# A change to a kernel

A Trainium2 kernel in raw Bass. Each change is traced through the code before it is run; then its result is given, and at the end why.

## The inputs

From the reference program:

~~~python
D_MODEL = 1024
BATCH = 1
SEQ = 256
DEPTH = 1
N_MOD = 6
EPS = 1e-6
GM_CHUNK = 128
GM_HEAD = 128
GM_GROUPS = D_MODEL // GM_HEAD
GM_WIDTH = GM_GROUPS * GM_HEAD
SSM_INNER = 2 * D_MODEL
SSM_HEAD_DIM = 64
SSM_HEADS = SSM_INNER // SSM_HEAD_DIM
SSM_GROUPS = 8
SSM_STATE = 128
SSM_CONV = 4
SSM_CHUNK = 128
CONV_DIM = SSM_INNER + 2 * SSM_GROUPS * SSM_STATE
D_FF = 4 * D_MODEL
IN_SIZES = (GM_WIDTH, GM_WIDTH, SSM_INNER, CONV_DIM, SSM_HEADS, D_MODEL, D_MODEL)
IN_WIDTH = sum(IN_SIZES)
MOBA_HEAD_DIM = 64
MOBA_HEADS = (D_MODEL // 2) // MOBA_HEAD_DIM
MOBA_WIDTH = MOBA_HEADS * MOBA_HEAD_DIM
MOBA_BLOCK = 256
MOBA_TOPK = 3
Q_BLOCK = 128
GLA_HEADS = 4
GLA_VAL_DIM = (D_MODEL // 2) // GLA_HEADS
GLA_KEY_DIM = GLA_VAL_DIM // 2
GLA_VWIDTH = GLA_HEADS * GLA_VAL_DIM
GLA_KWIDTH = GLA_HEADS * GLA_KEY_DIM
GLA_GATE_RANK = 16
GLA_GATE_TAU = 16.0
GLA_CHUNK = 64
MIX_WIDTH = MOBA_WIDTH + GLA_VWIDTH
D_FF_2 = 256 * ((8 * D_MODEL // 3 + 255) // 256)
CONV_WIDTH = 3
def setup_inputs(seed=0):
    out = dict(first_inputs(seed))
    for name, value in second_inputs(seed + 1).items():
        if name != "x":
            out[name + "_2"] = value
    return out
def setup_inputs(seed=0):
    import zlib
    import numpy as np
    out = dict(_drawn_inputs(seed))
    spreads = {}
    factors = {'gm_norm_w': 8.0,
     'gm_bs': 3.605,
     'conv_b': 8.0,
     'd_skip': 5.008,
     'ssm_norm_w': 4.883,
     'attn_norm_g_2': 3.033,
     'b_gate_2': 2.853,
     'gla_norm_g_2': 6.55,
     'ffn_norm_g_2': 3.97,
     'conv_b_2': 4.075,
     'final_norm_g_2': 2.848}
    for name, (base, spread) in spreads.items():
        noise = np.random.default_rng([zlib.crc32(name.encode()), seed]).standard_normal(out[name].shape)
        drawn = base * np.exp(spread * noise) if base else spread * noise
        out[name] = jnp.asarray(drawn.astype(out[name].dtype))
    for name, factor in factors.items():
        out[name] = (out[name] * factor).astype(out[name].dtype)
    return out
~~~

## The kernel

This version passes the check below. Parts that the changes do not touch are left out, as marked.

~~~python
from contextlib import ExitStack, contextmanager
import concourse.bass as bass
from concourse import mybir
ALU = mybir.AluOpType
ACT = mybir.ActivationFunctionType
AX_X = mybir.AxisListType.X
F32 = mybir.dt.float32
F32R = mybir.dt.float32r
U32 = mybir.dt.uint32
P = 128
T = 256
TT = T // P
D = 1024
KT = D // P
EPS = 1e-6
NT = 4
SLOTS = 4
# ... lines 18 to 23 left out
GLA_HEADS = 4
# ... lines 25 to 30 left out
COL, NCOLS = {}, 0
# ... lines 32 to 36 left out
GROUP, _g = {}, 0
for _name, _c, _n in STAGES:
    GROUP[_name] = _g
    _g += _c * _n
MOD_FIRST = 4
MOD_SPARE = 2
# ... lines 43 to 45 left out
EVAC_XBC, EVAC_ZG, EVAC_FF1, EVAC_IN2, EVAC_UP = 4, 12, 20, 28, 34
RES_OUT, RES_FF2, RES_OUT2, RES_DOWN = 0, 8, 16, 24
N_READY = 6
UNITS = 6
# ... lines 50 to 76 left out
def two_blocks(nc, panels, x_t, cols_d, square_d, ws_t, bs_rows, wdt_d, wglr_d, wgu_d, rope_d, levels_d, neg_d, out):
    with ExitStack() as ctx:
        def at(name, kb, shape, dt=F32):
            return nc.alloc_sbuf_tensor_at(name, [P] + shape, dt, offset=16896 + int(kb * 1024))
        def sem(name):
            return ctx.enter_context(nc.semaphore(name))
# ... lines 83 to 85 left out
        spare = at("spare", 16, [MOD_SPARE, SLOTS, 1024])
# ... lines 87 to 90 left out
        zg = at("zg", 104, [32, T])
# ... lines 92 to 101 left out
        conv_acc = at("conv_acc", 152, [2, NT, T])
        conv_in = at("conv_in", 160, [2, NT, T + 3])
# ... lines 104 to 131 left out
        og2 = at("og2", 123, [GLA_HEADS, T])
# ... lines 133 to 146 left out
        ones = at("ones", 180.25, [P])
# ... lines 148 to 151 left out
        silu_c = at("silu_c", 182.5, [8])
        eps = at("eps", 182.625, [1])
        zero8 = at("zero8", 182.6875, [8])
# ... lines 155 to 164 left out
        wglr_hi = at("wglr_hi", 192.5, [KT, 16], F32R)
        wglr_lo = at("wglr_lo", 193.5, [KT, 16], F32R)
# ... lines 167 to 172 stand in the diff
        small = at("small", 204.5, [96])
        exp_a = at("exp_a", 205, [HEADS])
        junk = at("junk", 205.25, [16])
        taps_sb = at("taps_sb", 205.5, [20])
        upto, after, ident, turn = (square[:, i, :] for i in range(4))
        proj_ps = ctx.enter_context(nc.psum_tensor("proj_ps", [P, 2, NT * T], F32))
        aux = ctx.enter_context(nc.psum_tensor("aux", [P, 4, 512], F32))
        landed = [sem(f"landed_{s}") for s in range(SLOTS)]
        spare_in = [sem(f"spare_in_{n}") for n in range(MOD_SPARE * SLOTS)]
# ... lines 182 to 184 left out
        evac_act = sem("evac_act")
        evac_dve = sem("evac_dve")
        names = {
# ... lines 188 to 194 stand in the diff
            "convolution": "conv_pool conv_done xbc_done",
            "SSD": "stg_ok upto_ok xw_ok cin_ok t_mm cb_mm seg_mm cum_mm st_mm y_mm xdt_ok cbm_ok m_ok y_ok "
# ... lines 197 to 200 left out
            "GLA": "wglr_hi_ok wglr_ok glr_mm glr_ok gate_mm gx_abs gx_exp gx_u gx_ln g_log lev_d lev_e lev_x lev_mm lev_ok "
                   "og_mm og_sq og_ms og_rt og_diag og_row gla_f gla_h gla_ok",
# ... lines 203 to 207 left out
        S = {n: sem(n) for line in names.values() for n in line.split()}
        def col(name, k=0, n=1):
            return cols[:, COL[name] + k:COL[name] + k + n]
# ... lines 211 to 214 left out
        def _(sp):
# ... lines 216 to 218 left out
            for s in range(SLOTS):
                sp.dma_start(spare[:, 0, s, :], panels[SLOTS + s]).then_inc(spare_in[s], 16)
            sp.dma_start(xres[:], x_t).then_inc(S["x_in"], 16)
            for s in range(SLOTS):
                sp.dma_start(spare[:, 1, s, :], panels[2 * SLOTS + s]).then_inc(spare_in[SLOTS + s], 16)
# ... lines 224 to 237 left out
        def flat(ap):
            return ap.rearrange("p a b -> p (a b)")
        @block.gpsimd
        def _(pool):
# ... lines 242 to 247 stand in the diff
            pool.wait_ge(S["early_in"], 32)
            pool.wait_ge(S["sgu_in"], 32)
            nc.gpsimd.affine_select(out=wst[:], in_=wst[:], pattern=[[0, GROUPS_SGU], [1, P]], base=0,
                                    channel_multiplier=-1, compare_op=ALU.is_ge, fill=0.0).then_inc(S["ws_masked"], 1)
            def two_taps(dst, src, taps, scale, bias, conv_t, done):
                nc.gpsimd.tensor_scalar(out=dst, in0=src[:, taps - 1:taps - 1 + T], scalar1=scale(taps - 1), scalar2=bias,
                                        op0=ALU.mult, op1=ALU.add)
                step(nc.gpsimd.tensor_scalar(out=conv_t, in0=src[:, taps - 2:taps - 2 + T], scalar1=scale(taps - 2),
                                             scalar2=0.0, op0=ALU.mult, op1=ALU.add))
                nc.gpsimd.tensor_tensor(out=dst, in0=dst, in1=conv_t, op=ALU.add).then_inc(done, 1)
            def chunk_taps(c, name, taps):
                for at_col, where, width in ((0, name + "_w", NT * taps), (16, name + "_b", NT)):
                    src = cols[:, bass.ds(c * width + COL[where], width)] if not isinstance(c, int) else col(where, c * width, width)
                    settle(pool)
# ... lines 262 to 273 stand in the diff
            conv_chunk(0, 0)
# ... lines 275 to 281 stand in the diff
                nc.gpsimd.tensor_copy(stg[:, par, 0:2], xbc[:, bass.ds(g * 2, 2), :])
                nc.gpsimd.tensor_copy(stg[:, par, 2:3], xbc[:, bass.ds(g + 16, 1), :])
# ... lines 284 to 295 left out
                                        in1=spread(dts[:, 2, 0, bass.ds(g * HPG, HPG)], 2, 64),
                                        op=ALU.mult).then_inc(S["xw_ok"], 1)
# ... lines 298 to 307 stand in the diff
            ssd_side(7, 1)
            pool.wait_ge(S["late_in"], 80)
            q_all = flat(gqk[:, 0:2])
            k_all = flat(gqk[:, 2:4])
# ... lines 312 to 320 left out
            for w, x in enumerate((q_sb, k_sb)):
                pool.wait_ge(evac_act, EVAC_IN2 + 2 + w)
                nc.gpsimd.tensor_tensor(out=rope_c[:, w], in0=x[:], in1=spread(rope_sb[:, 0], 1, NT), op=ALU.mult
                                        ).then_inc(S["cos_ok"], 1)
            def fconv_chunk(c, par):
                pool.wait_ge(evac_act, EVAC_UP + c + 1)
# ... lines 327 to 337 left out
        def _(act):
            def split_hi(g, s, rg=None):
                rg = landed_group(g) if rg is None else rg
                act.wait_ge(landed[s], rg * 16 + 16)
                need(act, used, g * SLOTS + (s + 1 - SLOTS))
                nc.scalar.copy(w_hi[:, s, :], raw[:, s, :]).then_inc(hi_done, 1)
            def split_all(g, rg=None):
                for s in range(SLOTS):
                    split_hi(g, s, rg)
            def evac(dst, g, par, func=ACT.Copy):
# ... lines 348 to 350 left out
                src = proj_ps[:, par].rearrange("p (n t) -> p n t", n=dst.shape[1])
                if func == ACT.Copy:
                    return nc.scalar.copy(dst, src).then_inc(evac_act, 1)
                return nc.scalar.activation(dst, src, func).then_inc(evac_act, 1)
            def squares(j, res=None, weight=None):
                for k in range(4 * j, 4 * j + 4):
# ... lines 357 to 359 left out
                    if weight:
                        nc.scalar.activation(tmp_a[:, k], xres[:, k], ACT.Square, scale=weight(k)).then_inc(S["sqw_done"], 1)
            def root(n, src=None):
                if src is None:
                    act.wait_ge(S["ms_mm"], n + 1)
                nc.scalar.activation(stat[:, 0], aux[:, 2, 0:TT] if src is None else src, ACT.Sqrt, bias=eps[:]
                                     ).then_inc(S["rt_done"], 1)
            def norm_hi(a, shift, beside):
                for k in range(KT):
                    act.wait_ge(S["nrm_t"], KT * a + k + 1)
                    nc.scalar.activation(act_hi[:, k], tmp_a[:, k], ACT.Identity, bias=shift(k)).then_inc(S["nrm_hi"], 1)
                    beside(k)
# ... lines 372 to 379 stand in the diff
            act.wait_ge(S["ready"], N_READY)
            root(0)
            act.wait_ge(S["early_in"], 32)
            nc.scalar.copy(wdt_hi[:], wdt[:]).then_inc(S["wdt_hi_ok"], 1)
            norm_hi(0, lambda k: modc[:, k:k + 1], lambda k: split_hi(0, k // 2) if k % 2 else None)
            for j in range(2):
                split_all(GROUP["v"] + j + 1)
                evac(v_sb[:, :, 512 * j:512 * j + 512], GROUP["v"] + j, j, ACT.Gelu_apprx_tanh)
            act.wait_ge(evac_act, 2)
            for t in range(TT):
                nc.scalar.activation(flat(tmp_b[:, 4 * t:4 * t + 4]), v_sb[:, t], ACT.Square,
                                     accum_out=small[:, t:t + 1]).then_inc(S["v_ss"], 1)
            act.wait_ge(S["v_ss"], 2)
            nc.scalar.activation(small[:, 2:4], small[:, 0:2], ACT.Sqrt, bias=eps[:], scale=1.0 / D).then_inc(S["v_rt"], 1)
            for s in range(SLOTS):
                split_hi(GROUP["u"] + 1, s)
                if s == 0:
                    act.wait_ge(S["dt_abs"], 1)
                    nc.scalar.activation(dts[:, 5], dts[:, 4], ACT.Exp, scale=-1.0).then_inc(S["dt_exp"], 1)
# ... lines 399 to 407 left out
            def conv_silu(c, par, fixed):
                act.wait_ge(S["conv_done"], c * NT + (NT + NT))
                dst = xbc[:, 4 * c:4 * c + 4] if fixed else xbc[:, bass.ds(c * NT, NT), :]
                settle(act)
                nc.scalar.activation(dst, conv_acc[:, par], ACT.Silu).then_inc(S["xbc_done"], 1)
            def conv_step(c, par, silu=True):
# ... lines 414 to 420 left out
                need(act, S["conv_done"], c * NT)
                evac(conv_in[:, par, :, 3:3 + T], c + GROUP["xbc"], par)
# ... lines 423 to 427 left out
            conv_silu(6, 0, True)
            act.wait_ge(S["sgu_done"], 1)
            act.wait_ge(S["wdt_ok"], 1)
# ... lines 431 to 439 stand in the diff
                nc.scalar.activation(z, z, ACT.Silu).then_inc(S["silu_z"], 1)
            def gated_square(g):
# ... lines 442 to 450 left out
            def ssd_act(g, par, first=False, last=False):
                act.wait_ge(S["cb_mm"], g + 1)
                nc.scalar.copy(b_tok[:], aux[:, 1, T:T + P]).then_inc(S["btok_ok"], 1)
                for c in range(2):
                    act.wait_ge(S["seg_mm"], g * 2 + (c + 3))
                    nc.scalar.activation(flat(decay[:, c]), aux[:, 2 + c], ACT.Exp).then_inc(S["decay_ok"], 1)
# ... lines 457 to 460 left out
                nc.scalar.activation(flat(c_in[:]), aux[:, 0], ACT.Exp).then_inc(S["ecum_ok"], 1)
# ... lines 462 to 480 left out
            nc.scalar.activation(zg[:, 16:24], zg[:, 16:24], ACT.Sigmoid).then_inc(S["sig_ok"], 1)
            split_hi(GROUP["ssm"], 0)
            act.wait_ge(S["gs_ok"], SSD_GROUPS + 1)
            nc.scalar.activation(g_stat[:, 1], g_stat[:, 0], ACT.Sqrt, bias=eps[:]).then_inc(S["grt_ok"], 1)
            split_hi(GROUP["ssm"], 1)
            nc.scalar.activation(zg[:, 24:32], zg[:, 24:32], ACT.Sigmoid).then_inc(S["sig_ok"], 1)
# ... lines 487 to 491 left out
            for j in range(2):
# ... lines 493 to 495 left out
                nc.scalar.copy(act_hi[:, 4 * j:4 * j + 4], zg[:, 16 + 4 * j:20 + 4 * j]).then_inc(S["mix_h"], 1)
# ... lines 497 to 529 left out
            def level_exp(e):
# ... lines 531 to 534 left out
                nc.scalar.activation(view[:, :, 0:m], view[:, :, 0:m], ACT.Exp, scale=-1.0).then_inc(S["lev_e"], 1)
# ... lines 536 to 538 left out
            nc.scalar.copy(gqk[:, 2:4], proj_ps[:, 0, 2 * T:].rearrange("p (n t) -> p n t", n=2)).then_inc(evac_act, 1)
# ... lines 540 to 543 left out
            nc.scalar.activation(gt[:, 1], gt[:, 0], ACT.Exp, scale=-1.0).then_inc(S["gx_exp"], 1)
# ... lines 545 to 560 left out
            def moba_exp(w):
                act.wait_ge(S["max_ok"], w + 1)
                n = 4 if w < 2 else 2
                for h in range(n):
                    part = prob[:, w, h * (512 // n):(h + 1) * (512 // n)]
                    last = nc.scalar.activation(part, part, ACT.Exp, bias=small[:, 32 + 4 * w + h:33 + 4 * w + h], scale=0.125,
                                                accum_out=small[:, 64 + 4 * w + h:65 + 4 * w + h])
                last.then_inc(S["exp_ok"], 1)
            def moba_keys(w):
                act.wait_ge(S["pt_mm"], w + 1)
                nc.scalar.copy(prob_t[:, w], aux[:, 1]).then_inc(S["pt_ok"], 1)
            for w in range(2 * SLOTS):
                split_hi(i2 + 6 + w // SLOTS, w % SLOTS)
                if w == 0:
                    act.wait_ge(S["og_mm"], 1)
# ... lines 576 to 591 stand in the diff
            squares(0, RES_OUT2)
            for s in range(SLOTS - 1):
                split_hi(GROUP["up"], s)
            squares(1, RES_OUT2)
            root(3)
            norm_hi(3, lambda k: zero8[:, k:k + 1], ahead(GROUP["up"]))
# ... lines 598 to 633 left out
        def _(dve):
            step = Steps(dve, S["dve_step"])
            tt, ts, stt = nc.vector.tensor_tensor, nc.vector.tensor_scalar, nc.vector.scalar_tensor_tensor
# ... lines 637 to 639 left out
            def split_all(g):
                for s in range(SLOTS):
                    split_lo(g, s)
            def mod_panel(src, par, s, done, count):
                acc = mod_acc[:, par]
                for k in range(2):
                    half, c_k = src[:, 512 * k:512 * k + 512], silu_c[:, 2 * s + k:2 * s + k + 1]
                    if s == 0 and k == 0:
                        step(ts(out=acc, in0=half, scalar1=c_k, scalar2=0.0, op0=ALU.mult, op1=ALU.add))
                    elif k == 0:
                        step(stt(out=acc, in0=half, scalar=c_k, in1=acc, op0=ALU.mult, op1=ALU.add))
                    else:
                        stt(out=acc, in0=half, scalar=c_k, in1=acc, op0=ALU.mult, op1=ALU.add).then_inc(done, 1)
                        dve.wait_ge(done, count)
            def mod_raw_panel(rg, par, s):
                dve.wait_ge(landed[s], rg * 16 + 16)
                mod_panel(raw[:, s], par, s, taken, rg * SLOTS + (s + 1))
            def mod_evac(m):
                dve.wait_ge(S["mod_mm"], m + 1)
                tt(out=modc[:, bass.ds(m * 4, 4)], in0=aux[:, 3, 0:4], in1=cols[:, bass.ds(m * 4 + COL["b_mod"], 4)],
                   op=ALU.add).then_inc(S["mod_done"], 1)
# ... lines 661 to 663 left out
            def broadcast(n, src):
                tt(out=diag[:], in0=spread(ident, 1, TT), in1=spread(src, 2, P), op=ALU.mult).then_inc(S["rs_done"], 1)
                dve.wait_ge(S["rs_mm"], n + 1)
            rs_ps = aux[:, 3, 0:T]
            def norm_apply(a, scale, shift, beside):
                for k in range(KT + 2):
# ... lines 670 to 672 left out
                    if k >= 2:
                        dve.wait_ge(S["nrm_hi"], KT * a + k - 1)
                        stt(out=act_lo[:, k - 2], in0=tmp_a[:, k - 2], scalar=shift(k - 2), in1=act_hi[:, k - 2].bitcast(F32),
                            op0=ALU.add, op1=ALU.subtract).then_inc(S["nrm_lo"], 1)
# ... lines 677 to 684 left out
            def add_residual(j, par, gate=None):
                for nt in range(NT):
                    k = 4 * j + nt
                    src = proj_ps[:, par, nt * T:nt * T + T]
                    if gate is None:
                        last = tt(out=xres[:, k], in0=xres[:, k], in1=src, op=ALU.add)
                    else:
                        last = stt(out=xres[:, k], in0=src, scalar=modc[:, gate + k:gate + k + 1], in1=xres[:, k],
                                   op0=ALU.mult, op1=ALU.add)
                    last.then_inc(S["res_ok"], 1)
            nc.vector.memset(ones[:], 1.0).then_inc(S["ready"], 1)
            nc.vector.memset(avg_d[:], 1.0 / D).then_inc(S["ready"], 1)
            nc.vector.memset(avg_g[:], 1.0 / 256).then_inc(S["ready"], 1)
            nc.vector.memset(avg_v[:], 1.0 / P).then_inc(S["ready"], 1)
            nc.vector.memset(eps[:], EPS).then_inc(S["ready"], 1)
            nc.vector.memset(zero8[:], 0.0).then_inc(S["ready"], 1)
            for n, (name, credit) in enumerate((("conv_done", NT), ("xbc_done", 1), ("seg_mm", 2), ("cum_mm", 1), ("ecum_ok", 1),
                                                ("state_ok", 1), ("y_ok", 2), ("gs_mm", 1), ("gs_ok", 1), ("fc_done", NT), ("glu_f", 1))):
                nc.vector.memset(junk[:, n:n + 1], 0.0).then_inc(S[name], credit)
            dve.wait_ge(S["cols_in"], 16)
# ... lines 705 to 722 stand in the diff
            step(ts(out=modc[:, 8:16], in0=modc[:, 8:16], scalar1=1.0, scalar2=None, op0=ALU.add))
            norm_apply(0, lambda k: modc[:, 8 + k:9 + k], lambda k: modc[:, k:k + 1],
# ... lines 725 to 727 left out
            for g in range(1, GROUP["u"] + 1):
                split_all(g)
            u1 = GROUP["u"] + 1
            dve.wait_ge(S["dt_mm"], 1)
            step(tt(out=dts[:, 3], in0=aux[:, 0, 0:TT * HEADS].rearrange("p (t h) -> p t h", t=TT),
                    in1=spread(col("dt_bias", 0, HEADS), 1, TT), op=ALU.add))
            stt(out=dts[:, 4], in0=dts[:, 3], scalar=-1.0, in1=dts[:, 3], op0=ALU.mult, op1=ALU.max).then_inc(S["dt_abs"], 1)
            split_lo(u1, 0)
            dve.wait_ge(S["dt_exp"], 1)
            ts(out=dts[:, 6], in0=dts[:, 5], scalar1=1.0, scalar2=None, op0=ALU.add).then_inc(S["dt_u"], 1)
# ... lines 738 to 751 left out
            nc.vector.memset(conv_in[:, :, :, 0:3], 0.0).then_inc(S["padded"], 1)
            split_all(GROUP["xbc"])
            dve.wait_ge(S["sgu_in"], 32)
            dve.wait_ge(evac_act, EVAC_XBC)
            for g in range(GROUPS_SGU):
                if g % 2 == 0:
                    dve.wait_ge(S["sgu_mm"], g // 2 + 1)
                last = stt(out=sgu_t[:, g].rearrange("p (c i) -> p c i", c=TT),
                           in0=aux[:, g // 2, (g % 2) * T:(g % 2) * T + T].rearrange("p (c i) -> p c i", c=TT),
                           scalar=col("gm_norm_w", g), in1=spread(bs_sb[:, g], 1, TT), op0=ALU.mult, op1=ALU.add)
# ... lines 762 to 764 left out
            def last_taps(c, par, nt):
                dve.wait_ge(S["conv_pool"], c * NT + (nt + 1))
                acc, src = conv_acc[:, par, nt], conv_in[:, par, nt]
                w = c * (NT * 4) + nt * 4
# ... lines 769 to 774 stand in the diff
                        split_lo(c + (GROUP["xbc"] + 1), s)
                    if not first:
                        last_taps(c - 1, 1 - par, s)
# ... lines 778 to 782 left out
            with step.loop(3, 2 * NT) as i:
                conv_step(i * 2 + 2, 0)
                conv_step(i * 2 + 3, 1)
            zg0 = landed_group(GROUP["zg"])
            dve.wait_ge(S["mod_mm"], MOD_FIRST - 1)
            for s in range(SLOTS):
# ... lines 789 to 795 stand in the diff
                tt(out=xdt[:].rearrange("p c (h d) -> p c h d", h=HPG),
                   in0=aux[:, 0].rearrange("p (c h d) -> p c h d", c=2, h=HPG),
# ... lines 798 to 801 left out
                dve.wait_ge(S["mod_mm"], g + MOD_FIRST)
                for c in range(2):
                    if not last:
                        mod_raw_panel(g * 2 + (zg0 + 3), 1 - par, 2 * c)
                        mod_raw_panel(g * 2 + (zg0 + 3), 1 - par, 2 * c + 1)
# ... lines 807 to 822 left out
                tt(out=y, in0=y, in1=zg[:, bass.ds(g * 2, 2), :], op=ALU.mult).then_inc(S["g_ok"], 1)
# ... lines 824 to 828 left out
            dve.wait_ge(S["mod_done"], 12)
            step(ts(out=modc[:, 32:40], in0=modc[:, 32:40], scalar1=1.0, scalar2=None, op0=ALU.add))
            def branch_gm(j):
                dve.wait_ge(S["sig_ok"], 1)
                dve.wait_ge(used, (GROUP["gm"] + j + 1) * SLOTS)
                tt(out=zg[:, 16 + 4 * j:20 + 4 * j], in0=zg[:, 16 + 4 * j:20 + 4 * j],
                   in1=proj_ps[:, j].rearrange("p (n t) -> p n t", n=NT), op=ALU.mult).then_inc(evac_dve, 1)
# ... lines 836 to 855 left out
            for j in range(2):
# ... lines 857 to 861 left out
                tt(out=gb, in0=gb, in1=proj_ps[:, j].rearrange("p (n t) -> p n t", n=NT), op=ALU.mult).then_inc(evac_dve, 1)
                dve.wait_ge(evac_dve, 3 + j)
                tt(out=ga, in0=ga, in1=gb, op=ALU.add).then_inc(S["mix_f"], 1)
# ... lines 865 to 877 left out
            def ff1_step(c, par):
                split_all(c + (GROUP["ff1"] + 1))
                dve.wait_ge(evac_act, c + (EVAC_FF1 + 1))
# ... lines 881 to 916 left out
            stt(out=gt[:, 0], in0=og[:, 0:2], scalar=-1.0, in1=og[:, 0:2], op0=ALU.mult, op1=ALU.max).then_inc(S["gx_abs"], 1)
            split_lo(i2 + 2, 0)
            dve.wait_ge(S["gx_exp"], 1)
            ts(out=gt[:, 2], in0=gt[:, 1], scalar1=1.0, scalar2=None, op0=ALU.add).then_inc(S["gx_u"], 1)
# ... lines 921 to 962 left out
            def rope(w, x):
# ... lines 964 to 969 left out
                tt(out=x[:], in0=rope_c[:, w], in1=rope_s[:], op=ALU.add).then_inc(S["rope_ok"], 1)
# ... lines 971 to 978 left out
            def moba_max(w):
# ... lines 980 to 983 left out
                step(tt(out=part, in0=aux[:, 0].rearrange("p (h k) -> p h k", h=n), in1=spread(mask, 1, n), op=ALU.add))
                step(nc.vector.reduce_max(small[:, 4 * w:4 * w + n], part, AX_X))
                ts(out=small[:, 32 + 4 * w:32 + 4 * w + n], in0=small[:, 4 * w:4 * w + n], scalar1=-0.125, scalar2=None,
                   op0=ALU.mult).then_inc(S["max_ok"], 1)
            def moba_normalise(w):
                n = 4 if w < 2 else 2
                at_sum = 64 + 4 * w
                dve.wait_ge(S["exp_ok"], w + 1)
                step(nc.vector.reciprocal(small[:, at_sum:at_sum + n], small[:, at_sum:at_sum + n]))
                part = prob[:, w].rearrange("p (h k) -> p h k", h=n)
                tt(out=part, in0=part, in1=spread(small[:, at_sum:at_sum + n], 2, 512 // n), op=ALU.mult).then_inc(S["p_ok"], 1)
            for w in range(2 * SLOTS):
# ... lines 996 to 1003 stand in the diff
                    tt(out=og2[:].rearrange("p h (t i) -> p (h t) i", t=TT), in0=spread(ident, 1, GLA_HEADS * TT),
                       in1=spread(og_stat[:, 1], 2, P), op=ALU.mult).then_inc(S["og_diag"], 1)
                if w == 2:
                    dve.wait_ge(S["og_row"], 1)
                    step(tt(out=og[:], in0=og[:], in1=proj_ps[:, 0].rearrange("p (n t) -> p n t", n=GLA_HEADS), op=ALU.mult))
                    for h in range(GLA_HEADS):
                        last = stt(out=og[:, h], in0=og[:, h], scalar=col("gla_g", h), in1=gr_sb[:, h], op0=ALU.mult, op1=ALU.mult)
                    last.then_inc(S["gla_f"], 1)
                if w == 3:
# ... lines 1013 to 1018 stand in the diff
                dve.wait_ge(used, GROUP["out2"] * SLOTS + 6 + 2 * j)
                add_residual(j, j)
# ... lines 1021 to 1026 left out
            norm_apply(3, lambda k: col("ffn_g", k), lambda k: zero8[:, k:k + 1], ahead(GROUP["up"]))
# ... lines 1028 to 1036 left out
            def first_tap(c, par, nt):
                dve.wait_ge(S["fc_pool"], c * NT + (nt + 1))
                acc = fconv_acc[:, par, nt]
                stt(out=acc, in0=fconv_in[:, par, nt, 0:T], scalar=col_at("fconv_w", c * (NT * 3) + nt * 3), in1=acc,
                    op0=ALU.mult, op1=ALU.add).then_inc(S["fc_done"], 1)
# ... lines 1042 to 1077 left out
        def _(pe):
            mm = nc.tensor.matmul
# ... lines 1080 to 1113 left out
            def mean_square(n, j, weighted=False):
                for k in range(4 * j, 4 * j + 4):
                    for w, (sq, done) in enumerate(((tmp_b, "sq_done"), (tmp_a, "sqw_done"))[:1 + weighted]):
                        pe.wait_ge(S[done], (0 if w else KT * n) + k + 1)
                        for t in range(TT):
                            ins = mm(aux[:, 2, w * TT + t:w * TT + t + 1], sq[:, k, t * P:t * P + P], avg_d[:, 0:1],
                                     start=k + w + t == 0, stop=k == KT - 1, skip_group_check=True)
                if j == 1:
                    ins.then_inc(S["ms_mm"], 1)
# ... lines 1123 to 1144 stand in the diff
            for t in range(TT):
                for k in range(KT):
                    xh, xl = (a[:, k, t * P:t * P + P] for a in (act_hi, act_lo))
                    dst = aux[:, 0, t * HEADS:t * HEADS + HEADS]
                    mm(dst, xh, wdt_hi[:, k], start=k == 0, stop=False)
                    mm(dst, xh, wdt_lo[:, k], start=False, stop=False)
                    ins = mm(dst, xl, wdt_hi[:, k], start=False, stop=k == KT - 1)
            ins.then_inc(S["dt_mm"], 1)
            pe.wait_ge(evac_act, 1)
# ... lines 1154 to 1156 left out
            mm(aux[:, 1, 0:HEADS], after, dts[:, 1, 0], start=True, stop=True).then_inc(S["wend_mm"], 1)
            pe.wait_ge(evac_act, 2)
# ... lines 1159 to 1162 left out
            for g in range(GROUPS_SGU):
                for c in range(TT):
                    ins = mm(aux[:, g // 2, (g % 2) * T + c * P:(g % 2) * T + c * P + P], v_sb[:, c, g * P:g * P + P],
# ... lines 1166 to 1168 left out
            with pe.Fori(0, 4) as i:
                for par in range(2):
                    c = i * 2 + par
                    pe.wait_ge(evac_act, c + (EVAC_XBC - 1))
                    chunk(c + GROUP["xbc"], par, c + landed_group(GROUP["xbc"]))
            zg0 = landed_group(GROUP["zg"])
            pe.wait_ge(evac_act, EVAC_ZG - 1)
# ... lines 1176 to 1182 stand in the diff
                for k in range(2):
                    for t in range(TT):
                        ins = mm(aux[:, 1, 3 * P + t:3 * P + t + 1], g_sq[:, k, t * P:t * P + P], avg_g[:, 0:1],
                                 start=k + t == 0, stop=k == 1, skip_group_check=True)
                ins.then_inc(S["gs_mm"], 1)
            def ssd(g, par, first=False, last=False):
                x_hi, x_lo = (ya_hi, ya_lo) if last else (act_hi, act_lo)
                zg_panel = lambda s: panel(g + (GROUP["zg"] + 1), s, 1 - par, x_hi, x_lo, 2 * s, s == 0, s == SLOTS - 1,
                                           g * 2 + (zg0 + 2))
                x, b, c_t = stg[:, par, 0:2], stg[:, par, 2], stg[:, par, 3]
                pe.wait_ge(evac_act, g + EVAC_ZG)
# ... lines 1194 to 1207 left out
                for c in range(2):
# ... lines 1209 to 1211 left out
                    else:
                        pe.wait_ge(S["mod_done"], g + (MOD_FIRST + 1))
                    mm(aux[:, 2 + c], after, flat(a_upto[:, c]), start=True, stop=True).then_inc(S["seg_mm"], 1)
                zg_panel(1)
                pe.wait_ge(S["xdt_ok"], g + 1)
                mm(aux[:, 0], ones[:], flat(a_upto[:, 1]), start=True, stop=True).then_inc(S["cum_mm"], 1)
# ... lines 1218 to 1223 left out
                mm(aux[:, 1, 0:T], b_tok[:], xw[:], start=True, stop=True).then_inc(S["st_mm"], 1)
                y = lambda h, c: aux[64 * (h % 2):64 * (h % 2) + 64, 2, (h // 2) * T + c * P:(h // 2) * T + c * P + P]
                pe.wait_ge(S["m_ok"], g * 2 + 1)
                for h in range(HPG):
                    mm(y(h, 0), xdt[:, 0, 64 * h:64 * h + 64], decay[:, 0, h], start=True, stop=True)
# ... lines 1229 to 1232 left out
                for h in range(HPG):
                    mm(y(h, 1), xdt[:, 1, 64 * h:64 * h + 64], decay[:, 1, h], start=True, stop=False)
                    ins = mm(y(h, 1), state[:, 64 * h:64 * h + 64], c_in[:, h], start=False, stop=True)
# ... lines 1236 to 1242 stand in the diff
                ssd(i * 2 + 2, 0)
            ssd(7, 1, last=True)
            pe.wait_ge(evac_act, EVAC_ZG + 8)
            for s in range(SLOTS):
# ... lines 1247 to 1249 left out
                for q in ((), (), (0, 1), (2, 3))[s]:
                    pe.wait_ge(S["gdiag_ok"], q + 1)
                    pe.wait_ge(*((S["ecum_ok"], 9), (S["gs_ok"], 9), (S["y_ok"], 10), (S["mod_done"], 12))[q])
                    mm(aux[:, q], ones[:], flat(g_diag[:, q]), start=True, stop=True).then_inc(S["grow_mm"], 1)
# ... lines 1254 to 1269 left out
            with pe.Fori(0, 4) as i:
                for par in range(2):
                    c = i * 2 + par
                    pe.wait_ge(evac_act, c + (EVAC_FF1 - 1))
                    chunk(c + GROUP["ff1"], par, c + landed_group(GROUP["ff1"]), (S["nrm_lo"], KT))
            for j in range(2):
                pe.wait_ge(evac_act, EVAC_FF1 + 7 + j)
# ... lines 1277 to 1324 left out
            for c in range(2):
                pe.wait_ge(evac_act, EVAC_IN2 + 1 + c)
# ... lines 1327 to 1329 left out
            pe.wait_ge(evac_act, EVAC_IN2 + 3)
# ... lines 1331 to 1377 left out
            pe.wait_ge(evac_act, EVAC_IN2 + 4)
            for w in range(2 * SLOTS):
                if w < SLOTS:
                    token_panel(i2 + 5, w, 1)
                else:
                    if w == SLOTS:
# ... lines 1384 to 1389 stand in the diff
                    pe.wait_ge(evac_act, EVAC_IN2 + 5)
                    pe.wait_ge(S["lev_ok"], 9)
                    for h in range(GLA_HEADS):
                        dst = proj_ps[:, 0, h * T:h * T + T]
                        at_h = (h % 2) * 2 + h // 2
                        mm(dst[:, 0:P], gv_sb[:, 0, h * P:h * P + P], scores_t[:, 0, at_h], start=True, stop=True)
                        mm(dst[:, P:T], gv_sb[:, 1, h * P:h * P + P], scores_t[:, 1, at_h], start=True, stop=False)
                        ins = mm(dst[:, P:T], gv_sb[:, 0, h * P:h * P + P], scores_t[:, 2, at_h], start=False, stop=True)
                    ins.then_inc(S["og_mm"], 1)
                if w == 1:
                    pe.wait_ge(S["og_sq"], 1)
                    for h in range(GLA_HEADS):
                        for t in range(TT):
                            ins = mm(proj_ps[:, 0, h * TT + t:h * TT + t + 1], og2[:, h, t * P:t * P + P], avg_v[:, 0:1],
                                     start=True, stop=True)
# ... lines 1405 to 1415 stand in the diff
            for n in range(4, 8):
                out2_panel(n)
# ... lines 1418 to 1423 left out
            def up_chunk(c, par):
                pe.wait_ge(evac_act, c + (EVAC_UP - 1))
# ... lines 1426 to 1430 left out
            for j in range(2):
                par = (j + 1) % 2
                pe.wait_ge(evac_act, EVAC_UP + 10 + j)
# ... lines 1434 to 1444 left out
def kernel(**inputs):
# ... lines 1446 to 1470 left out
    def tiles(v):
# ... lines 1472 to 1514 left out
~~~

## The check

Each version is built for the chip and then run in the instruction-level simulator with its race detector on. The run must end, and the outputs must be finite and agree with the reference within bounds. A version can fail by a data race, a semaphore race, a deadlock, NaN or inf, wrong values, a read of memory that it has not written, or a refusal by the build. The simulator fills memory that was never written with NaN and refuses most reads of bytes that still belong to an earlier tile.

## Change 1, to the kernel above

~~~diff
--- before.py
+++ after.py
@@ -167,6 +167,8 @@
         dts = at("dts", 194.5, [8, TT, HEADS])
         dt_sb, a_sb, wend = dts[:, 0], dts[:, 1], dts[:, 2, 0]
         mod_acc = at("mod_acc", 196.5, [2, 512])
+        mod_scaled = at("mod_scaled", 72, [KT, 512])
+        mod_pool = at("mod_pool", 88, [512])
         diag = at("diag", 202.5, [TT, P])
         stat = at("stat", 204.875, [4, TT])
         conv_t = at("conv_t", 169, [NT, T])
@@ -188,7 +190,7 @@
             "SP or GpSimd or ACT loads": "cols_in x_in early_in sgu_in late_in",
             "an engine's own steps": "act_step dve_step pool_step",
             "memsets and first conversions": "ready padded c_ready wdt_hi_ok wdt_ok ws_masked exp_a_ok",
-            "modulation": "spare_used mod_mm mod_done",
+            "modulation": "spare_used scaled_ok pool_sum mod_mm mod_done",
             "RMS norms": "sq_done ms_mm rt_done rs_done nrm_t nrm_hi nrm_lo sqw_done rs_mm ratio_ok res_ok",
             "SGU": "v_ss v_rt v_ready sgu_mm sgu_y sgu_hi sgu_done",
             "dt": "dt_mm dt_abs dt_exp dt_u dt_ln dt_ok wend_mm wend_ok",
@@ -242,6 +244,13 @@
             step = Steps(pool, S["pool_step"])
             for dst, src in ((square, square_d), (wdt, wdt_d)):
                 pool.dma_start(dst[:], src).then_inc(S["early_in"], 16)
+            for k in range(1, KT):
+                pool.wait_ge(S["scaled_ok"], k + 1)
+                ins = nc.gpsimd.tensor_tensor(out=mod_pool[:], in0=mod_scaled[:, 0] if k == 1 else mod_pool[:], in1=mod_scaled[:, k],
+                                              op=ALU.add)
+                if k < KT - 1:
+                    step(ins)
+            ins.then_inc(S["pool_sum"], 1)
             pool.wait_ge(landed[3], (RAW_FIRST + 2) * 16)
             for dst, src in ((wst, ws_t), (bs_sb, bs_rows)):
                 pool.dma_start(dst[:], src).then_inc(S["sgu_in"], 16)
@@ -262,12 +271,12 @@
                     last = nc.gpsimd.tensor_copy(taps_sb[:, at_col:at_col + width], src)
                 step(last)
                 settle(pool)
-            def conv_chunk(c, par):
+            def conv_chunk(c, par, tiles=NT):
                 pool.wait_ge(evac_act, EVAC_XBC + c + 1)
                 need(pool, S["xbc_done"], c)
                 need(pool, S["conv_pool"], c * NT)
                 chunk_taps(c, "conv", 4)
-                for nt in range(NT):
+                for nt in range(tiles):
                     two_taps(conv_acc[:, par, nt], conv_in[:, par, nt], 4,
                              lambda j: taps_sb[:, 4 * nt + j:4 * nt + j + 1], taps_sb[:, 16 + nt:17 + nt], conv_t[:, nt], S["conv_pool"])
             per = NT + 1
@@ -275,7 +284,7 @@
             with step.loop(3, 2 * per) as i:
                 conv_chunk(i * 2 + 1, 1)
                 conv_chunk(i * 2 + 2, 0)
-            conv_chunk(7, 1)
+            conv_chunk(7, 1, tiles=2)
             def ssd_side(g, par):
                 pool.wait_ge(S["y_ok"], g + 1)
                 settle(pool)
@@ -298,10 +307,11 @@
                 pool.wait_ge(S["ecum_ok"], g + 2)
                 nc.gpsimd.tensor_tensor(out=c_in[:], in0=c_in[:], in1=spread(stg[:, par, 3, P:T], 1, HPG),
                                         op=ALU.mult).then_inc(S["cin_ok"], 1)
-            pool.wait_ge(S["xbc_done"], 8 + 1)
+            pool.wait_ge(S["xbc_done"], 7 + 1)
             pool.wait_ge(S["dt_ok"], 1)
             pool.wait_ge(S["wend_ok"], 1)
             ssd_side(0, 0)
+            pool.wait_ge(S["xbc_done"], 8 + 1)
             with pool.Fori(0, 3) as i:
                 ssd_side(i * 2 + 1, 1)
                 ssd_side(i * 2 + 2, 0)
@@ -372,8 +382,14 @@
             def ahead(g):
                 return lambda k: split_hi(g, SLOTS - 1) if k == 1 else None
             act.wait_ge(S["cols_in"], 16)
+            act.wait_ge(S["ready"], N_READY)
             nc.scalar.activation(silu_c[:], col("c", 0, 8), ACT.Silu).then_inc(S["c_ready"], 1)
             nc.scalar.activation(exp_a[:], col("a_log", 0, HEADS), ACT.Exp).then_inc(S["exp_a_ok"], 1)
+            act.wait_ge(S["c_ready"], 1)
+            for k in range(KT):
+                act.wait_ge(spare_in[k // 2], 16)
+                nc.scalar.activation(mod_scaled[:, k], spare[:, 0, k // 2, 512 * (k % 2):512 * (k % 2) + 512], ACT.Identity,
+                                     bias=zero8[:, 0:1], scale=silu_c[:, k:k + 1]).then_inc(S["scaled_ok"], 1)
             act.wait_ge(S["x_in"], 16)
             for j in range(2):
                 squares(j)
@@ -431,9 +447,11 @@
             for dst, src in ((rope_sb, rope_d), (level_sb, levels_d), (neg_sb, neg_d), (wgu, wgu_d), (wglr, wglr_d)):
                 act.dma_start(dst[:], src).then_inc(S["late_in"], 16)
             zg0 = landed_group(GROUP["zg"])
-            split_all(GROUP["zg"] + 1)
+            for s in range(SLOTS):
+                split_hi(GROUP["zg"] + 1, s)
+                if s == 2:
+                    conv_silu(7, 1, True)
             evac(zg[:, 0:4], GROUP["zg"], 0)
-            conv_silu(7, 1, True)
             def gate_silu(g):
                 z = zg[:, bass.ds(g * 2, 2), :]
                 settle(act)
@@ -576,16 +594,17 @@
                     nc.scalar.copy(og[:], proj_ps[:, 0].rearrange("p (n t) -> p n t", n=GLA_HEADS))
                     nc.scalar.activation(og2[:], proj_ps[:, 0].rearrange("p (n t) -> p n t", n=GLA_HEADS), ACT.Square
                                          ).then_inc(S["og_sq"], 1)
-                if w < UNITS:
-                    moba_exp(w)
-                if 1 <= w <= UNITS:
-                    moba_keys(w - 1)
                 if w == 1:
                     act.wait_ge(S["og_ms"], 1)
                     nc.scalar.activation(og_stat[:, 0], proj_ps[:, 0, 0:GLA_HEADS * TT], ACT.Sqrt, bias=eps[:]).then_inc(S["og_rt"], 1)
+                if w < UNITS:
+                    moba_exp(w)
                 if w == 3:
                     act.wait_ge(S["gla_f"], 1)
                     nc.scalar.copy(mix_hi[:, 0:4], og[:]).then_inc(S["gla_h"], 1)
+                if 1 <= w <= UNITS:
+                    moba_keys(w - 1)
+                if w == 3:
                     evac(mv_sb[:], i2 + 5, 1)
             act.wait_ge(S["ym_mm"], 1)
             nc.scalar.copy(flat(mix_hi[:, 4:8]), flat(aux[:, 2:4])).then_inc(S["ym_h"], 1)
@@ -705,18 +724,15 @@
             dve.wait_ge(S["c_ready"], 1)
             for s in range(SLOTS):
                 mod_raw_panel(0, 0, s)
-            for m in range(MOD_SPARE):
-                if m == 1:
-                    dve.wait_ge(S["mod_mm"], 1)
-                for s in range(SLOTS):
-                    dve.wait_ge(spare_in[m * SLOTS + s], 16)
-                    mod_panel(spare[:, m, s], 1 - m, s, S["spare_used"], m * SLOTS + s + 1)
+            for s in range(SLOTS):
+                dve.wait_ge(spare_in[SLOTS + s], 16)
+                mod_panel(spare[:, 1, s], 1, s, S["spare_used"], s + 1)
             inverse(0, stat[:, 1])
             dve.wait_ge(S["early_in"], 32)
             broadcast(0, stat[:, 1])
-            dve.wait_ge(S["mod_mm"], 2)
+            dve.wait_ge(S["mod_mm"], 1)
             for s in range(SLOTS):
-                mod_raw_panel(1, 1, s)
+                mod_raw_panel(1, 0, s)
             dve.wait_ge(S["mod_mm"], MOD_FIRST)
             tt(out=modc[:, 0:16], in0=aux[:, 1, 0:16], in1=col("b_mod", 0, 16), op=ALU.add).then_inc(S["mod_done"], MOD_FIRST)
             dve.wait_ge(S["mod_done"], MOD_FIRST)
@@ -769,6 +785,14 @@
                 step(stt(out=acc, in0=src[:, 1:1 + T], scalar=col_at("conv_w", w + 1), in1=acc, op0=ALU.mult, op1=ALU.add))
                 stt(out=acc, in0=src[:, 0:T], scalar=col_at("conv_w", w), in1=acc, op0=ALU.mult,
                     op1=ALU.add).then_inc(S["conv_done"], 1)
+            def all_taps(c, par, nt):
+                dve.wait_ge(evac_act, EVAC_XBC + c + 1)
+                acc, src = conv_acc[:, par, nt], conv_in[:, par, nt]
+                w = [col("conv_w", 4 * (NT * c + nt) + j) for j in range(4)]
+                step(ts(out=acc, in0=src[:, 3:3 + T], scalar1=w[3], scalar2=col("conv_b", NT * c + nt), op0=ALU.mult, op1=ALU.add))
+                step(stt(out=acc, in0=src[:, 2:2 + T], scalar=w[2], in1=acc, op0=ALU.mult, op1=ALU.add))
+                step(stt(out=acc, in0=src[:, 1:1 + T], scalar=w[1], in1=acc, op0=ALU.mult, op1=ALU.add))
+                stt(out=acc, in0=src[:, 0:T], scalar=w[0], in1=acc, op0=ALU.mult, op1=ALU.add).then_inc(S["conv_done"], 1)
             def conv_step(c, par, first=False, last=False):
                 for s in range(SLOTS):
                     if not last:
@@ -789,7 +813,11 @@
                 mod_raw_panel(zg0 + 1, 0, s)
             for s in range(SLOTS):
                 split_lo(GROUP["zg"] + 1, s)
-                last_taps(7, 1, s)
+                if s < 2:
+                    all_taps(7, 1, 2 + s)
+                if s == 2:
+                    last_taps(7, 1, 0)
+                    last_taps(7, 1, 1)
             mod_evac(MOD_FIRST)
             def ssd_dve(g, par, first=False, last=False):
                 dve.wait_ge(S["t_mm"], g + 1)
@@ -996,8 +1024,6 @@
                 if w < UNITS:
                     moba_max(w)
                 split_lo(i2 + 6 + w // SLOTS, w % SLOTS)
-                if w < UNITS:
-                    moba_normalise(w)
                 if w == 1:
                     dve.wait_ge(S["og_rt"], 1)
                     step(nc.vector.reciprocal(og_stat[:, 1], og_stat[:, 0]))
@@ -1013,6 +1039,8 @@
                     dve.wait_ge(S["gla_f"], 1)
                     dve.wait_ge(S["gla_h"], 1)
                     tt(out=mix_lo[:, 0:4], in0=og[:], in1=mix_hi[:, 0:4].bitcast(F32), op=ALU.subtract).then_inc(S["gla_ok"], 1)
+                if w < UNITS:
+                    moba_normalise(w)
             dve.wait_ge(S["ym_h"], 1)
             tt(out=flat(mix_lo[:, 4:8]), in0=flat(aux[:, 2:4]), in1=flat(mix_hi[:, 4:8]).bitcast(F32), op=ALU.subtract).then_inc(S["ym_ok"], 1)
             for j in range(2):
@@ -1123,22 +1151,22 @@
             def row_of(n):
                 pe.wait_ge(S["rs_done"], n + 1)
                 mm(aux[:, 3, 0:T], ones[:], flat(diag[:]), start=True, stop=True).then_inc(S["rs_mm"], 1)
-            def mod_sum(dst, par):
+            def mod_sum(dst, acc):
                 for nt in range(NT):
-                    ins = mm(dst[:, nt:nt + 1], mod_acc[:, par, nt * P:nt * P + P], ones[:, 0:1], start=True, stop=True)
+                    ins = mm(dst[:, nt:nt + 1], acc[:, nt * P:nt * P + P], ones[:, 0:1], start=True, stop=True)
                 ins.then_inc(S["mod_mm"], 1)
             pe.wait_ge(S["ready"], N_READY)
             pe.wait_ge(taken, SLOTS)
-            mod_sum(aux[:, 1, 0:4], 0)
+            mod_sum(aux[:, 1, 0:4], mod_acc[:, 0])
             for j in range(2):
                 mean_square(0, j)
+            pe.wait_ge(S["pool_sum"], 1)
+            mod_sum(aux[:, 1, 4:8], mod_pool[:])
             pe.wait_ge(S["spare_used"], SLOTS)
-            mod_sum(aux[:, 1, 4:8], 1)
-            pe.wait_ge(S["spare_used"], 2 * SLOTS)
-            mod_sum(aux[:, 1, 8:12], 0)
+            mod_sum(aux[:, 1, 8:12], mod_acc[:, 1])
             row_of(0)
             pe.wait_ge(taken, 2 * SLOTS)
-            mod_sum(aux[:, 1, 12:16], 1)
+            mod_sum(aux[:, 1, 12:16], mod_acc[:, 0])
             for j in range(2):
                 chunk_tokens(GROUP["v"] + j, j, (S["nrm_lo"], 0))
             pe.wait_ge(S["wdt_ok"], 1)
@@ -1176,7 +1204,7 @@
             chunk(GROUP["zg"], 0)
             pe.wait_ge(S["sgu_y"], 1)
             pe.wait_ge(taken, (zg0 + 2) * SLOTS)
-            mod_sum(aux[:, 3, 0:4], 0)
+            mod_sum(aux[:, 3, 0:4], mod_acc[:, 0])
             def group_sum(g):
                 pe.wait_ge(S["g2_ok"], g + 1)
                 pe.wait_ge(S["gs_ok"], g + 1)
@@ -1236,7 +1264,7 @@
                 ins.then_inc(S["y_mm"], 1)
                 if not last:
                     pe.wait_ge(taken, g * (2 * SLOTS) + (zg0 + 4) * SLOTS)
-                    mod_sum(aux[:, 3, 0:4], 1 - par)
+                    mod_sum(aux[:, 3, 0:4], mod_acc[:, 1 - par])
             ssd(0, 0, first=True)
             with pe.Fori(0, 3) as i:
                 ssd(i * 2 + 1, 1)
@@ -1384,6 +1412,11 @@
                         pe.wait_ge(S["gla_ok"], 1)
                         pe.wait_ge(evac_act, EVAC_IN2 + 6)
                     out2_panel(w - SLOTS)
+                if w == 2:
+                    pe.wait_ge(S["og_diag"], 1)
+                    for b in range(2):
+                        ins = mm(proj_ps[:, 0, b * 512:b * 512 + 512], ones[:], flat(og2[:, 2 * b:2 * b + 2]), start=True, stop=True)
+                    ins.then_inc(S["og_row"], 1)
                 if w < UNITS:
                     moba_scores(w)
                 if w == 0:
@@ -1405,11 +1438,6 @@
                     ins.then_inc(S["og_ms"], 1)
                 if 1 <= w <= UNITS:
                     moba_turn(w - 1)
-                if w == 2:
-                    pe.wait_ge(S["og_diag"], 1)
-                    for b in range(2):
-                        ins = mm(proj_ps[:, 0, b * 512:b * 512 + 512], ones[:], flat(og2[:, 2 * b:2 * b + 2]), start=True, stop=True)
-                    ins.then_inc(S["og_row"], 1)
                 for v in ((), (), (), (), (0, 1), (2, 3), (4,), (5,))[w]:
                     moba_values(v)
             pe.wait_ge(S["ym_ok"], 1)
~~~

### Trace

1. Hunks in order.
 - Allocations: `mod_scaled` at 72 KiB (8·512·4 = 16 KiB, to 88); `mod_pool` at 88 (2 KiB, to 90).
 - Names: `scaled_ok`, `pool_sum`.
 - Pool: seven adds over `mod_scaled` into `mod_pool`; `conv_chunk(7, 1, tiles=2)`; `ssd_side(0, 0)` behind `xbc_done` 8 instead of 9, with the wait for 9 after it.
 - ACT: `ready` is waited earlier; eight scaled products; `conv_silu(7)` moves between split 2 and split 3 of zg+1; MoBA blocks are reordered.
 - DVE: spare slot 0 is dropped; `mod_acc` parities and `mod_mm` thresholds change; `all_taps` is new; `moba_normalise` moves to the end.
 - PE: `mod_sum` takes the accumulator itself; new waits; the `og_row` block moves ahead of the scores.

2. Are the scaled products complete and correctly indexed? ACT waits `ready` 6, so `zero8` is written. It waits `c_ready` 1 after its own Silu, so `silu_c` has landed. Trip k=0 waits `spare_in[0]` 16 and reads columns 0:512 of slot 0 with `silu_c[:, 0:1]`. Trip k=3 reads slot 1, columns 512:1024, with column 3. Trip k=7 reads slot 3 with column 7. The old `mod_panel` used column 2*s+k on the same halves, so the products match. Scale and bias as [P,1] operands are legal for ACTIVATE. DVE performs the six `ready` memsets without any wait, so the earlier ACT wait closes no cycle.

3. Pool sum. k=1 waits `scaled_ok` 2 and adds products 0 and 1; k=4 waits 5; k=7 waits 8 and increments `pool_sum`. `step(ins)` after k=1..6 separates each read of `mod_pool` from its writer, using the same helper that `two_taps` relies on. Each instruction carries one increment. All operands are SBUF, so the bar on GpSimd touching PSUM is not involved. Pool issues both `early_in` loads first, so DVE's `early_in` wait does not depend on this loop.

4. Do the modulation counts agree? PE waits `taken` 4, sums acc 0 into columns 0:4, `mod_mm` 1. After `mean_square` it waits `pool_sum`, columns 4:8, `mod_mm` 2. It waits `spare_used` 4, which DVE reaches at s=3 with count s+1; acc 1 goes to 8:12, `mod_mm` 3. After `row_of(0)` and `taken` 8, acc 0 goes to 12:16, `mod_mm` 4. Panels 4..7 were spare slot 0 and 8..11 spare slot 1, so the columns keep their meaning.
 DVE overwrites acc 0 for raw group 1 after `mod_mm` 1, which follows its only reader. The later `mod_raw_panel(zg0 + 1, 0, s)` stands after a wait of only `MOD_FIRST - 1` = 3, while acc 0 is now read by the fourth sum. Could it overwrite early? DVE itself waited `mod_mm` 4 before forming `modc[:, 0:16]`, so that read is finished.

5. Cycle at the start? ACT goes scaled, squares, root(0). Root needs `ms_mm`, which PE issues before waiting `pool_sum`. DVE's `inverse` needs the root, and its `broadcast` waits for `row_of(0)`. PE reaches that after `pool_sum` and `spare_used` 4; DVE issues the latter before it blocks, and Pool's sum needs nothing behind that block. No circle forms.

6. Do the new bytes at 72..90 KiB belong to something live? `spare` covers 16..48, `zg` begins at 104, `conv_acc` at 152. The placements between 48 and 104 are left out. The first printed ACT evacuation into a large buffer, `v_sb`, follows PE's token chunks, which follow `pool_sum` in PE order. Anything first written by such a chain is later than the adds. Whether `xres` or the square temporaries lie there is not shown; this remains open.
 Spare slot 0 is now read by ACT rather than DVE, and its later occupant is likewise not printed.

7. Convolution chunk 7. Pool gives `conv_pool` 28 + 2 = 30. `last_taps(7, 1, 0)` waits 29 and `(7, 1, 1)` waits 30. DVE computes tiles 2 and 3 with `all_taps(7, 1, 2 + s)` at s=0,1. `conv_done` is credit 4 + 28 + 2 + 2 = 36, and `conv_silu(7)` waits 28+8 = 36. The taps: for nt=2, weight indices 4*(28+2)+j = 120+j against the old 7*16+8 = 120. Source offsets 3,2,1,0 pair with j=3,2,1,0; bias index is 30. Values agree, and each accumulator step is separated by `step`.

8. Write-after-read on `conv_acc[:, 1, 2:4]`: `all_taps` waits only `evac_act` 12, the evacuation of chunk 7 (4+8). The old path went through Pool's `need(pool, S["xbc_done"], 7)`, that is Silu 5 finished. Is Silu 5 before that evacuation on ACT? The evacuation needs `conv_done` 28, so DVE's own chunk 5 writes are complete. The chunk loop is partly left out, but `conv_silu(6, 0, True)` follows it, which puts Silu 5 in an earlier or the same step. The Trainium skill's "TensorE: Matmul & The Clock Gate" gives ACT a strict FIFO queue and says only PE reorders. An evacuation issued after Silu 5 then bounds it. The exact place in the step is unseen.

9. Does `conv_silu(7)` between splits deadlock? ACT has done splits 0,1,2. DVE needs exactly those for `split_lo` 0,1,2, then the last taps, and only then split 3. ACT waits 36, which DVE reaches without split 3. PE needs nothing from chunk 7's Silu for the zg chunk. The circle stays open.

10. `ssd_side(0, 0)` at `xbc_done` 8 = credit 1 + Silus 0..6, tiles 0..27. It reads tiles 0,1 and g+16 = 16; the C tile, by the four-part `stg`, should be 24, in chunk 6. The 9 wait precedes g=1, whose C tile would be 25, and g=4, which would need 28. Order suffices. `stg` is written while DVE and ACT may still use conv chunk 7; its address is left out.

11. MoBA order.
 - w=0: PE scores, `og_mm`; ACT squares, exp(0); DVE max(0), split, normalise(0).
 - w=1: PE scores(1), then `og_ms`, then turn(0) on normalise(0)'s `p_ok`. ACT takes `og_ms`, `og_rt`, exp(1), keys(0). DVE max(1), split, takes `og_rt`, `og_diag`, normalise(1). PE needs no normalise(1) before `og_ms`, so it closes.
 - w=2: PE finds `og_diag` from DVE's w=1, writes proj bank pair 0, scores(2). The Sqrt reader of that PSUM completed before `og_diag`. DVE takes `og_row`, then normalise(2).
 - w=3: ACT exp(3), waits `gla_f` (given at w=2), `gla_h`, then keys(2), whose turn(2) has `p_ok` 3. DVE takes `gla_h`, then normalise(3) on `exp_ok` 4.
 - w=4: PE's `gla_ok` and `evac_act` come from w=3. w=5..7 add no moved waits beyond normalise following its exp.
 `prob`, and `small` from 32 and 64, are indexed per w, so the delayed normalise overwrites nothing of another unit.

12. PSUM banks: sums write bank 1 of `aux` while ACT reads bank 2, and DVE reads bank 1 only after `mod_mm` 4. Each sum column is a closed start/stop matmul, so cleared bits harm none.

13. Weighing. Every printed count, index and chain agrees. The remaining exposure includes aliasing in unseen lines: 72..90 KiB, spare slot 0's later occupant, and `stg` against the conv buffers; a fault there could be a data race. The riskiest new access is `all_taps` writing `conv_acc`, closed by `dve.wait_ge(evac_act, EVAC_XBC + c + 1)` with ACT's FIFO order. The forecast is a pass.

Verdict before the run: it passes the check (chance of passing: 75 in 100).

### Result

The version passed the check.

## Why change 1 passed

A near version deadlocked:

~~~text
DeadlockException: Deadlock detected!
simulate(): machine quiescent with 48 timeline(s) still parked — deadlock:
  core 0 I-1069: parked on SemWait { wait: SyncWait { sync_type: semaphore, id: 164, ant_name: Some("conv_done"), wait_mode: sem_ge_imm, wait_value: Some(36), wait_reg: None }, receive_overhead_ns: 4 }
  core 0 I-2687: parked on SemWait { wait: SyncWait { sync_type: semaphore, id: 112, ant_name: Some("hi_done"), wait_mode: sem_ge_imm, wait_value: Some(56), wait_reg: None }, receive_overhead_ns: 7 }
[cut]
~~~

From that version to this one:

~~~diff
--- before.py
+++ after.py
@@ -815,7 +815,8 @@
                 split_lo(GROUP["zg"] + 1, s)
                 if s < 2:
-                    last_taps(7, 1, s)
-                else:
-                    all_taps(7, 1, s)
+                    all_taps(7, 1, 2 + s)
+                if s == 2:
+                    last_taps(7, 1, 0)
+                    last_taps(7, 1, 1)
             mod_evac(MOD_FIRST)
             def ssd_dve(g, par, first=False, last=False):
~~~

The fragile place is the circle between ACT and DVE around chunk 7. ACT now issues `conv_silu(7, 1, True)` after `split_hi` for s=2 and before s=3. It waits `conv_done` for `c * NT + (NT + NT)` = 36: credit 4, 28 from chunks 0 to 6, and 4 from chunk 7. So all four tiles must come from DVE before DVE needs the fourth split.

They do. `all_taps(7, 1, 2 + s)` gives two at s=0 and s=1. `if s == 2:` then issues `last_taps(7, 1, 0)` and `last_taps(7, 1, 1)`. Their `conv_pool` waits, 29 and 30, are met by `conv_chunk(7, 1, tiles=2)`, which brings that semaphore to 28 + 2 = 30.

The near version issued one tile after each `split_lo`, so the fourth, `all_taps(7, 1, 3)`, stood behind `split_lo` for s=3. `conv_done` stopped at 35. The message shows one instruction parked on `conv_done` 36, likely ACT's Silu, and one on `hi_done` 56, likely DVE's fourth split. With 12 groups before zg, group `GROUP["zg"] + 1` ends at 14 · 4 = 56.

The rule comes from the code and the message: a wait cannot be met by work queued behind something that the waiting engine issues only later.

The trace in hindsight. The forecast was right. Step 9 decided it: DVE finishes chunk 7's taps after splits 0, 1 and 2, which is exactly what the near version's message tests. Step 7's counts, 30 for `conv_pool` and 36 for `conv_done`, recompute. Steps 6, 8 and 10 rested partly on left-out lines: what lies at 72 to 90 KiB, spare slot 0's later occupant, where Silu 5 stands in the loop, and the address of `stg`. The pass settles these for the simulator's race detector only; the chip was not run.

To carry over. When a consumer's wait is moved between two steps of a handshake, count how many of the awaited increments the other engine issues before it needs the step that now follows the wait.
